# A change to a kernel

A Trainium2 kernel in Tile. Each change is traced through the code before it is run; then its result is given, and at the end why.

## The inputs

From the reference program:

~~~python
D_MODEL = 1024
BATCH = 1
SEQ = 256
DEPTH = 1
N_META = 16
GDN_HEADS = 8
GDN_DK = 128
GDN_DV = 128
CONV_WIDTH = 4
CHUNK = 64
ATT_HEADS = 8
ATT_KV_HEADS = 2
ATT_HD = 128
ATT_GROUP = ATT_HEADS // ATT_KV_HEADS
IDX_HEADS = 8
IDX_HD = 64
TOPK_MAX = 256
Q_BLOCK = 128
ROPE_THETA = 10000.0
D_FF = 4 * D_MODEL
EPS = 1e-6
GDN_QK_W = GDN_HEADS * GDN_DK
GDN_V_W = GDN_HEADS * GDN_DV
ATT_Q_W = ATT_HEADS * ATT_HD
ATT_KV_W = ATT_KV_HEADS * ATT_HD
SPLITS = (GDN_QK_W, GDN_QK_W, GDN_V_W, GDN_V_W, GDN_HEADS, GDN_HEADS,
          ATT_Q_W, ATT_KV_W, ATT_KV_W, IDX_HEADS * IDX_HD, IDX_HD, IDX_HEADS,
          D_MODEL, D_MODEL)
N_IN = sum(SPLITS)
GRID_W = 64
CTX_LEN = 256
N_HEADS = 8
HEAD_DIM = D_MODEL // 16
QK_W = N_HEADS * 2 * HEAD_DIM
V_W = N_HEADS * 2 * HEAD_DIM
ATTN_SCALE = HEAD_DIM ** -0.5
ROT_FREQS = HEAD_DIM // 4
ROPE_BASE = 10000.0
LAMBDA_STD = 0.1
F_GROUPS = 4
F_GROUP_DIM = D_MODEL // 8
F_W = F_GROUPS * F_GROUP_DIM
Q_OFF = 0
K_OFF = Q_OFF + QK_W
def setup_inputs(seed=0):
    out = dict(first_inputs(seed))
    for name, value in second_inputs(seed + 1).items():
        if name != "x":
            out[name + "_2"] = value
    return out
def setup_inputs(seed=0):
    import zlib
    import numpy as np
    out = dict(_drawn_inputs(seed))
    spreads = {}
    factors = {'gdn_norm': 3.819,
     'post_mix_norm': 3.606,
     'pre_mlp_norm': 4.044,
     'post_mlp_norm': 4.626,
     'ctx_2': 3.254,
     'b_mod_2': 4.923,
     'norm1_g_2': 8.0,
     'norm2_g_2': 8.0,
     'lam_q1_2': 64.0,
     'lam_k1_2': 8.0,
     'lam_q2_2': 8.0,
     'lam_k2_2': 7.838,
     'subln_g_2': 44.262,
     'b_router_group_2': 8.0,
     'b_router_expert_2': 25.706,
     'final_g_2': 23.389}
    for name, (base, spread) in spreads.items():
        noise = np.random.default_rng([zlib.crc32(name.encode()), seed]).standard_normal(out[name].shape)
        drawn = base * np.exp(spread * noise) if base else spread * noise
        out[name] = __import__('jax').numpy.asarray(drawn.astype(out[name].dtype))
    for name, factor in factors.items():
        out[name] = (out[name] * factor).astype(out[name].dtype)
    return out
~~~

## The kernel

This version passes the check below. Parts that the changes do not touch are left out, as marked.

~~~python
import math
from contextlib import ExitStack, nullcontext
import numpy as np
import concourse.bacc as bacc
import concourse.bass as bass
import concourse.tile as tile
from concourse import mybir
from concourse.bass_utils import run_bass_kernel_spmd
F32 = mybir.dt.float32
F32R = mybir.dt.float32r
I32 = mybir.dt.int32
AF = mybir.ActivationFunctionType
OP = mybir.AluOpType
AX = mybir.AxisListType
D = 1024
KT = 8
NM = 16
S = 256
T = NM + S
NH = 8
EPS = 1e-6
NEG = -1e30
SENT = -3e38
TOPK = 64
TOK = [(16, 128), (144, 128), (0, 16)]
def consts_np():
# ... lines 27 to 37 left out
    c["m32"] = np.tile(m32, (4, 1))
    def rotm(block, half):
        r = np.zeros((128, 128), f)
        for b in range(0, 128, block):
            for i in range(half):
                r[b + i + half, b + i] = -1.0
                r[b + i, b + i + half] = 1.0
        return r
# ... lines 46 to 48 left out
    def tables(dim, reps):
        inv = (f(10000.0) ** (-np.arange(0, dim, 2, dtype=f) / f(dim))).astype(f)
        ang = (np.arange(T, dtype=f)[:, None] * inv[None, :]).astype(f)
        a = np.tile(ang.T, (2 * reps, 1))
        return np.cos(a).astype(f), np.sin(a).astype(f)
# ... lines 54 to 60 left out
    a = np.tile(ang.T, (2, 1))
# ... lines 62 to 72 left out
    c["iota"] = np.tile(np.arange(1000, 1064, dtype=f), (128, 1))
    c["pri"] = np.tile(np.arange(4, 0, -1, dtype=f), (128, 1))
    c["j9"] = np.tile(np.arange(9, dtype=f), (128, 1))
    c["r64"] = np.tile(np.repeat(np.arange(0, 192, 64, dtype=f), 16), (128, 1))
    c["eid"] = np.tile(np.tile(np.arange(16, dtype=f), 3), (128, 1))
    c["pri12"] = np.tile(np.arange(12, 0, -1, dtype=f), (128, 1))
    return c
def pack(parts):
    off, o = {}, 0
    for k, v in parts.items():
        off[k] = (o, v.shape[1])
        o += v.shape[1]
    return np.ascontiguousarray(np.concatenate(list(parts.values()), axis=1)), off
def cols(v):
    return np.ascontiguousarray(v.reshape(-1, 128).T)
def slabs(w, m=2):
    k, n = w.shape
    return np.ascontiguousarray(
        w.reshape(k // 128, 128, n // (128 * m), m, 128).transpose(2, 1, 3, 0, 4))
# ... lines 92 to 151 left out
class Build:
    def __init__(self, tc, A, offs, out, dbg):
        self.tc, self.nc, self.A, self.out = tc, tc.nc, A, out
        self.o1, self.o2, self.o3, self.ov = offs
        self.nraw, self.cached, self.nsm = 0, None, 999
        self.dbg = dbg or (lambda *a: None)
    def C(self, k):
        if k == "ident":
            return self.identm
        if k in self.o1:
            o, w = self.o1[k]
            return self.c1[:, o:o + w]
        if k in self.o3:
            o, w = self.o3[k]
            return self.c3[:, o:o + w]
        o, w = self.o2[k]
        return self.c2[:, o:o + w]
    def V(self, k, j=0, w=1):
        o, _ = self.ov[k]
        return self.vec[:, o + j:o + j + w]
    def T(self, shape, name, dt=F32):
        return self.mo.tile(shape, dt, name=name)
    def tab(self, shape, name):
        n = int(np.prod(shape[1:]))
        o = self.tabs[:, self.ntab:self.ntab + n]
        self.ntab += n
        return self.shaped(o, shape[1:])
    def small(self, shape, name):
        n = int(np.prod(shape[1:]))
        if self.nsm + n > 272:
            self.sm, self.nsm = self.R([128, 272], "small"), 0
        o = self.sm[:, self.nsm:self.nsm + n]
        self.nsm += n
        return self.shaped(o, shape[1:])
    def slot(self, tag, name, shape=(KT, S), dt=F32):
        w = KT * T if tag[0] == "b" else KT * S
        t = self.sl.tile([128, w], dt, name=name, tag=tag, bufs=1)
        n = int(np.prod(shape))
        assert n <= w, (tag, name, shape)
        t = t[:, :n]
        return self.shaped(t, shape)
    @staticmethod
    def shaped(t, shape):
        if len(shape) == 1:
            return t
        names = "abcd"[:len(shape)]
        return t.rearrange("p (%s) -> p %s" % (" ".join(names), " ".join(names)),
                           **dict(zip(names[:-1], shape[:-1])))
    AHEAD = 85
    GROUPS = {}
# ... lines 202 to 212 left out
    def R(self, shape, tag, bufs=2, dt=F32):
        if tag not in self.GROUPS:
            return self.rot.tile(shape, dt, name=tag, tag=tag, bufs=bufs)
        t, b, w = self.GROUPS[tag]
        n = int(np.prod(shape[1:]))
        assert n <= w, (tag, shape)
        o = self.rot.tile([128, w], dt, name=tag, tag=t, bufs=b)[:shape[0], :n]
        return self.shaped(o, shape[1:])
    BANKS = {"d": 2, "g": 3, "r": 3}
    def P(self, tag):
        return self.ps.tile([128, 512], F32, name=tag, tag=tag, bufs=self.BANKS[tag])
    def load(self, src, shape):
        self.nraw += 1
        raw = self.slot(("s9", "s10")[self.nraw % 2], "raw", shape)
        self.nc.sync.dma_start(raw, src)
        return raw
    def parts(self):
        return ("s11", "s12") if self.nraw % 2 else ("s13", "s14")
    def wparts(self, src):
        m, kts = src.shape[1:3]
        with self.tc.high_priority(self.AHEAD):
            raw = self.load(src, (m, kts, 128))
            ws = []
            for j, tag in enumerate(self.parts()):
                w = self.slot(tag, "w", (2, m // 2, kts, 128), F32R)
                self.split(w[:, 0], w[:, 1], raw[:, j * (m // 2):(j + 1) * (m // 2)], self.nc.vector)
                ws += [(w[:, 0, i], w[:, 1, i]) for i in range(m // 2)]
        return ws
    def wmoving(self, src):
        nc = self.nc
        with self.tc.high_priority(self.AHEAD):
            raw = self.load(src, (2, KT, 128))
            wh, wl = [self.slot(tag, "w", (2, KT, 128), F32R) for tag in self.parts()]
            for j in range(2):
                self.split(wh[:, j], wl[:, j], raw[:, j], nc.vector)
        return wh, wl
    def slab(self, name, n):
        src = self.A[name]
        m = src.shape[2]
        if self.cached is None or self.cached[0] != (name, n // m):
            self.cached = (name, n // m), self.wparts(src[n // m])
        return self.cached[1][n % m]
    def ws(self, ps, w, x, ts, m=128, first=True, last=True, kts=KT):
        nc = self.nc
        wh, wl = w
        xh, xl = x
        for k in range(kts):
            nc.tensor.matmul(ps, wh[:, k, :m], xh[:, k, ts], start=first and k == 0, stop=False)
            nc.tensor.matmul(ps, wl[:, k, :m], xh[:, k, ts], start=False, stop=False)
        for k in range(kts):
            nc.tensor.matmul(ps, wh[:, k, :m], xl[:, k, ts], start=False, stop=last and k == kts - 1)
    def split(self, h, l, src, eng=None):
        nc = self.nc
        nc.scalar.activation(h, src, AF.Copy)
        (eng or nc.gpsimd).tensor_tensor(l, src, h.bitcast(F32), op=OP.subtract)
    def either(self, k):
        return self.nc.gpsimd if k % 2 else self.nc.vector
    def stats(self, tag, cols=3):
        st = self.P(tag)
        self.nc.tensor.matmul(st[:, :cols], self.zcol.to_broadcast([128, 128]), self.ones[:, :cols],
                              start=True, stop=False)
        return st
    def sumsq(self, st, x, tiles, k, eng=None, alone=KT):
        nc = self.nc
        sq = self.R([128, x.shape[1]], "nt")
# ... lines 278 to 282 left out
        if k % 4 == 3 or k >= alone - 1:
            for i in reversed(range(len(tiles))):
                t0, n = tiles[i]
                nc.tensor.matmul(st[:n, i:i + 1], self.sq[:, t0:t0 + n], self.ones[:, 0:1], start=False,
                                 stop=k == KT - 1 and i == 0)
    def rstd(self, st, nt, dim, eps):
        nc = self.nc
        v = self.R([128, 4], "rv")
        nc.vector.tensor_scalar(v[:, :nt], st[:, :nt], 1.0 / dim, eps, op0=OP.mult, op1=OP.add)
        r = self.R([128, 4], "rr")
        nc.gpsimd.tensor_tensor(r[:, :nt], v[:, :nt], self.mhalf[:, 0:1].to_broadcast([128, nt]), op=OP.pow)
        return r
    def rstd_bcast(self, st, tiles, dim, eps, tag="g"):
        nc = self.nc
        r = self.rstd(st, len(tiles), dim, eps)
        rb = self.P(tag)
        for i, (t0, n) in enumerate(tiles):
            ins = nc.tensor.transpose(rb[:, t0:t0 + n], r[:n, i:i + 1].to_broadcast([n, 128]), self.C("ident")[:n, :n])
        self.bcast = ins.ins
        return rb
# ... lines 303 to 309 left out
        self.mhalf = self.T([128, 1], "mhalf")
# ... lines 311 to 328 left out
        st = self.stats("g")
# ... lines 330 to 341 left out
    def proj(self, name, j=0, toff=0, m=128):
        ps = self.P("d")
        w = self.slab("w1", W1[name] + j)
        o = ps[:m, :T - toff]
        self.ws(o, w, (self.xh, self.xl), slice(toff, T), m)
        return o
    def gdn_inputs(self):
        nc = self.nc
        V = self.V
# ... lines 351 to 383 left out
        nc.scalar.activation(ab, ab, AF.Exp, scale=-1.0)
# ... lines 385 to 457 left out
        for _ in index:
            pass
    def square_sums(self, g, sq):
        nc = self.nc
        n = T if g < 2 else S
        pq = self.P("g")
        for j in range(4):
            nc.tensor.matmul(pq[32 * j:32 * j + 32, :n], self.ones[:, 0:32], sq[:, j, :n], start=True, stop=True)
        s4 = self.R([128, T], "nt")
        nc.scalar.activation(s4[:, :n], pq[:, :n], AF.Copy)
        for i, (t0, m) in enumerate(TOK[:3 if g < 2 else 2]):
            c = i * 16 + 4 * g
            t0 -= T - n
            nc.tensor.matmul(self.ss[:m, c:c + 4], s4[:, t0:t0 + m], self.C("ident")[:, ::32], start=True, stop=True)
    def tr_v(self, h, v2):
        nc = self.nc
        pt = self.P("g")
        for i, (t0, n) in enumerate(TOK):
            nc.tensor.transpose(pt[:n, i * 128:(i + 1) * 128], v2[:, t0:t0 + n], self.C("ident"))
            o = self.vb[:, i, h] if i < 2 else self.vbm[:, h]
            nc.scalar.activation(o, pt[:n, i * 128:(i + 1) * 128], AF.Copy, scale=self.cV[:n, i, h:h + 1])
    def tr_k(self, h):
        nc = self.nc
        pt = self.P("g")
        for i, (t0, n) in enumerate(TOK):
            if i == 1:
                continue
            nc.tensor.transpose(pt[:n, i * 128:(i + 1) * 128], self.k2[:, h, t0:t0 + n], self.C("ident"))
            o = self.kt[:, h] if i < 2 else self.ktm[:, h]
            nc.scalar.activation(o, pt[:n, i * 128:(i + 1) * 128], AF.Copy, scale=self.cT[:n, i, h:h + 1])
# ... lines 488 to 509 left out
    def gdn_prep(self):
        nc = self.nc
        C = self.C
# ... lines 513 to 519 left out
        for i in range(2):
            t0 = TOK[i][0]
            for hb in range(0, NH, 4):
# ... lines 523 to 526 left out
                E = self.R([128, 4, 128], "E", 2)
# ... lines 528 to 568 left out
    def gdn_inverse(self):
        nc = self.nc
        L, TT, TL = self.L, self.TT, self.TL
        C = self.C
# ... lines 573 to 629 left out
        Y = self.P("g")
# ... lines 631 to 634 left out
        Ys = self.R([128, 16, 32], "Ys", 1)
# ... lines 636 to 638 left out
        Z = self.P("g")
# ... lines 640 to 647 left out
        Y = self.P("g")
        Ys = self.R([128, 16, 32], "Ys", 1)
        Z = self.P("g")
# ... lines 651 to 666 left out
        for i in range(2):
            Y = self.P("g")
# ... lines 669 to 673 left out
            Z = self.P("g")
# ... lines 675 to 729 left out
        nc.vector.tensor_scalar(v, v, EPS, None, op0=OP.add)
# ... lines 731 to 751 left out
    def rope(self, ps, out, rot, cos, sin, n):
        nc = self.nc
        raw = self.R([128, T], "rraw", 2)
        nc.scalar.activation(raw[:, :n], ps, AF.Copy)
        rp = self.P("r")
        nc.tensor.matmul(rp[:, :n], rot, raw[:, :n], start=True, stop=True)
        t = self.R([128, T], "rt", 2)
        nc.vector.tensor_tensor(t[:, :n], rp[:, :n], sin, op=OP.mult)
        nc.gpsimd.tensor_tensor(raw[:, :n], raw[:, :n], cos, op=OP.mult)
        nc.gpsimd.tensor_tensor(out, raw[:, :n], t[:, :n], op=OP.add)
    def index_queries(self):
        C = self.C
        m = self.slot("s7", "dsa", (1792,))
        self.iqT = m[:, 0:1024].rearrange("p (a b) -> p a b", a=4)
        self.av = m[:, 1024:1792].rearrange("p (a b c) -> p a b c", a=3, b=2)
        m = self.early[:, 0:4 * T].rearrange("p (a b) -> p a b", a=4)
        self.akT, self.bias = m[:, 0:2], m[:, 2:4]
        for j in range(4):
            self.rope(self.proj("iq", j, NM), self.iqT[:, j], C("roti"), C("cosi")[:, NM:], C("sini")[:, NM:], S)
    def dsa_inputs(self):
        nc = self.nc
        C = self.C
# ... lines 774 to 833 left out
        def transposed(lg, i, ptA, ptM, ptB):
            pt = self.P("r")
            nc.tensor.transpose(pt[:, 0:128], lg[:, 16:144], self.C("ident"))
            nc.tensor.transpose(pt[:16, 256:384], lg[:, 0:16], self.C("ident"))
            if i == 1:
                nc.tensor.transpose(pt[:, 128:256], lg[:, 144:272], self.C("ident"))
                nc.scalar.activation(ptB, pt[:, 128:256], AF.Copy)
            nc.scalar.activation(ptA[:, i], pt[:, 0:128], AF.Copy)
            nc.vector.tensor_copy(ptM[:, i], pt[:16, 256:384])
# ... lines 843 to 864 left out
    def zgate(self):
        nc = self.nc
        self.z2 = self.slot("s5", "z2")
        for h in range(NH):
            ps = self.proj("gz", h, NM)
            nc.scalar.activation(self.z2[:, h], ps, AF.Tanh, scale=0.5)
            nc.vector.scalar_tensor_tensor(self.z2[:, h], self.z2[:, h], 1.0, ps, op0=OP.add, op1=OP.mult)
    def gates(self):
        nc = self.nc
        self.ga, self.gb = self.slot("s8", "ga"), self.slot("s2", "gb")
        for name, g in (("gta", self.ga), ("gtb", self.gb)):
            for k in range(KT):
                ps = self.proj(name, k, NM)
                nc.scalar.activation(g[:, k], ps, AF.Tanh, scale=0.5)
        next(self.mods)
# ... lines 880 to 898 left out
        st = self.tot = self.stats("r", 2)
# ... lines 900 to 904 left out
    def gated_sum(self, h, l, a, tb, pb):
        nc = self.nc
        b = self.R([128, S], "mb", 2)
        nc.vector.scalar_tensor_tensor(b, tb, 1.0, pb[:, :S], op0=OP.add, op1=OP.mult)
        nc.vector.tensor_tensor(a, a, b, op=OP.add)
        self.split(h, l, a)
    REAL = [(0, 128), (128, 128)]
    def add_normed(self, h, res, x, tot, gain, eps=EPS, late=False):
        nc = self.nc
        rb = self.rstd_bcast(tot, self.REAL, D, eps)
        st = self.stats("r", 2)
        for k in range(KT):
            t = self.R([128, S], "ma", 2)
            nc.vector.scalar_tensor_tensor(t, x[:, k], self.V(gain, k), rb[:, :S], op0=OP.mult, op1=OP.mult)
            eng = nc.gpsimd if k in (1, 3) or k % 2 and not late else nc.vector
            eng.tensor_tensor(h[:, k], res[:, k], t, op=OP.add)
            self.sumsq(st, h[:, k], self.REAL, k, alone=4 if late else KT)
        return st
# ... lines 923 to 942 left out
        acc = [self.P(t) for t in "gggr"]
# ... lines 944 to 963 left out
        def down(fb):
            for n in range(8):
                if (fb, n) in ((1, 4), (2, 2), (2, 7)):
                    next(self.mods)
                self.ws(acc[n // 2][:, (n % 2) * S:(n % 2 + 1) * S], self.slab("wdn", fb * 8 + n),
                        us[fb % 2], al, first=False, last=fb == 3 and n % 2 == 1)
# ... lines 970 to 980 left out
    def modulation(self):
        nc = self.nc
        V = self.V
# ... lines 984 to 997 left out
        M = lambda part, c: mod[:, part * 8:part * 8 + 8, c]
# ... lines 999 to 1004 left out
        def loaded(r):
            raws = []
            for j in range(2):
                s = ("b0", "s4", "s3")[(r * 2 + j) % 3] if r < 4 else ("s4", "s6")[j]
                raws.append(self.slot(s, "wmod", (4, 4, 128)))
                nc.sync.dma_start(raws[j], self.A["wmod"][r, j])
            return lambda k: raws[k // 4][:, :, k % 4]
# ... lines 1012 to 1054 left out
    def modulated(self, x, tot, c, h, l, meanwhile=None):
        nc = self.nc
        rb = self.rstd_bcast(tot, self.REAL, D, EPS)
        if meanwhile:
            with self.tc.issue_after(self.bcast):
                meanwhile()
        for k in range(KT):
            t = self.R([128, S], "mb", 2)
            nc.vector.scalar_tensor_tensor(t, x[:, k], self.a1[:, c, k:k + 1], rb[:, :S], op0=OP.mult, op1=OP.mult)
            nc.scalar.activation(h[:, k], t, AF.Identity, bias=self.sh1(k, c), scale=1.0)
            nc.vector.scalar_tensor_tensor(l[:, k], t, self.sh1(k, c), h[:, k].bitcast(F32), op0=OP.add,
                                           op1=OP.subtract)
    def ctx_in(self):
        ctxT = self.slot("s7", "ctxT")
        self.nc.scalar.dma_start(ctxT, self.A["ctxT"])
        tot = self.stats("r", 2)
        for k in range(KT):
            self.sumsq(tot, ctxT[:, k], self.REAL, k)
        self.cx = self.slot("b1", "cxh", dt=F32R), self.slot("b2", "cxl", dt=F32R)
        self.modulated(ctxT, tot, 1, *self.cx)
        self.kc, self.vc = self.slot("s7", "kc"), self.slot("s8", "vc", (2, 1024))
        self.v = [self.vc[:, 0], self.vc[:, 1]]
    def keys(self, x, out, rope):
        for h in range(NH):
            ps = self.P("d")
            w = self.slab("w2", 8 + h)
            with self.tc.issue_after(self.bcast) if h >= 7 and not rope else nullcontext():
                self.ws(ps[:, :S], w, x, slice(0, S))
            if rope:
                self.rope2(ps, out[:, h])
            else:
                self.nc.scalar.activation(out[:, h], ps[:, :S], AF.Copy)
    def rope2(self, ps, out):
        C = self.C
        self.rope(ps[:, :S], out, C("rotx"), C("cosx"), C("sinx"), S)
# ... lines 1090 to 1132 left out
    def attention(self):
        nc = self.nc
        V = self.V
# ... lines 1136 to 1148 left out
        def probs(h, i):
            st = self.R([128, 8], "ast", 4)
            ps = [self.P("r"), self.P("r")]
            for n, kk in enumerate((self.kc, self.kl)):
                for c in range(2):
                    p = slice(64 * c, 64 * c + 64)
                    nc.tensor.matmul(ps[c][:, n * S:(n + 1) * S], self.qT[p, h, i * 128:(i + 1) * 128], kk[p, h],
                                     start=True, stop=True)
            pr = []
            for c in range(2):
                nc.vector.tensor_reduce(st[:, c:c + 1], ps[c], axis=AX.X, op=OP.max)
                nc.vector.tensor_scalar(st[:, 2 + c:3 + c], st[:, c:c + 1], -sc, None, op0=OP.mult)
                e = self.R([128, 512], "pe", 4)
                nc.scalar.activation(e, ps[c], AF.Exp, bias=st[:, 2 + c:3 + c], scale=sc,
                                     accum_out=st[:, 4 + c:5 + c])
                pr.append(e)
            nc.vector.reciprocal(st[:, 6:8], st[:, 4:6])
            nc.vector.tensor_tensor(st[:, 7:8], st[:, 7:8], nlam, op=OP.mult)
# ... lines 1167 to 1169 left out
        def transposed(pr):
            pt = self.P("g")
            for kt in range(4):
                nc.tensor.transpose(pt[:, kt * 128:(kt + 1) * 128], pr[:, kt * 128:(kt + 1) * 128], self.C("ident"))
            aT = self.R([128, 512], "aT", 2)
            nc.scalar.activation(aT, pt, AF.Copy)
            return aT
        def heads(aT, h):
            po = self.P("g")
            for kt in range(4):
                nc.tensor.matmul(po[:, :128], aT[:, kt * 128:(kt + 1) * 128],
                                 self.v[kt][:, h * 128:(h + 1) * 128], start=kt == 0, stop=kt == 3)
            sq = self.R([128, 128], "osq2", 2)
            s = self.R([128, 4], "oss2", 3)
            nc.scalar.activation(sq, po[:, :128], AF.Square, accum_out=s[:, 0:1])
            nc.vector.tensor_scalar(s[:, 1:2], s[:, 0:1], 1.0 / 128, EPS, op0=OP.mult, op1=OP.add)
            nc.gpsimd.tensor_tensor(s[:, 2:3], s[:, 1:2], self.mhalf, op=OP.pow)
            o = self.R([128, 128], "on", 3)
            nc.vector.tensor_scalar(o, po[:, :128], s[:, 2:3], None, op0=OP.mult)
            return o
        def out(o, h, i):
            pt = self.P("g")
            nc.tensor.transpose(pt[:, :128], o, self.C("ident"))
            ts = slice(i * 128, (i + 1) * 128)
            nc.scalar.activation(ah[:, h, ts], pt[:, :128], AF.Copy, scale=sub)
            nc.vector.scalar_tensor_tensor(al[:, h, ts], pt[:, :128], sub, ah[:, h, ts].bitcast(F32), op0=OP.mult,
                                           op1=OP.subtract)
        N = len(units)
        pr, aT, on = {}, {}, {}
        for u in range(N + 3):
            if u < N:
                pr[u] = probs(*units[u])
            if 1 <= u <= N:
                aT[u - 1] = transposed(pr.pop(u - 1))
            if 2 <= u <= N + 1:
                on[u - 2] = heads(aT.pop(u - 2), units[u - 2][0])
            if u >= 3:
                out(on.pop(u - 3), *units[u - 3])
        self.att = (ah, al)
    def fourier(self, f, g):
        nc = self.nc
        C = self.C
# ... lines 1212 to 1215 left out
        G = [self.R([128, 256], "fG") for i in range(2)]
# ... lines 1217 to 1222 left out
        for i in range(2):
            nc.tensor.matmul(ps[:, :S], G[i][:, 0:128], cn[:, i], start=i == 0, stop=False)
            nc.tensor.matmul(ps[:, :S], G[i][:, 128:256], sn[:, i], start=False, stop=i == 1)
        nc.scalar.activation(fh[:, g], ps[:, :S], AF.Copy)
        nc.vector.tensor_tensor(fl[:, g], ps[:, :S], fh[:, g].bitcast(F32), op=OP.subtract)
    def merge2(self):
        nc = self.nc
        al = slice(0, S)
        mh, ml = self.slot("b3", "m2h", dt=F32R), self.slot("b4", "m2l", dt=F32R)
        for k in range(KT):
            if k % 4 == 0:
                pf = []
                for j in range(4):
                    ps = self.P("d")
                    self.ws(ps[:, :S], self.slab("wfo", k + j), self.fo, al, kts=4)
                    a = self.R([128, S], "ma", 2)
                    nc.vector.scalar_tensor_tensor(a, self.gf2[:, k + j], 1.0, ps[:, :S], op0=OP.add, op1=OP.mult)
                    pf.append(a)
            pa = self.P("d")
            self.ws(pa[:, :S], self.slab("wao", k), self.att, al)
            self.gated_sum(mh[:, k], ml[:, k], pf[k % 4], self.ga2[:, k], pa)
        st = self.tot = self.stats("r", 42)
        self.xh, self.xl = self.slot("s4", "xh", (2, D), F32R), self.slot("s2", "xl", (2, D), F32R)
        for k in range(KT):
            ps = self.P("d")
            self.ws(ps[:, :S], self.slab("wao", 8 + k), (mh, ml), al)
            h = self.h[:, k]
            nc.vector.scalar_tensor_tensor(h, ps[:, :S], self.hg1[:, k:k + 1], h, op0=OP.mult, op1=OP.add)
            for i in range(2):
                nc.tensor.matmul(st[:, 2 + i * 20:22 + i * 20], h[:, i * 128:(i + 1) * 128], self.wr[:, k], start=False,
                                 stop=False)
            self.sumsq(st, h, self.REAL, k, nc.vector if k > 3 else nc.gpsimd)
            pt = self.P("g")
            for i in range(2):
# ... lines 1257 to 1261 left out
    def router_weights(self):
        nc = self.nc
        wr = self.R([128, KT, 20], "ma")
        nc.scalar.dma_start(wr, self.A["wr"])
        pb = self.P("g")
        for k in range(KT):
            nc.tensor.matmul(pb[:, :20], self.sh2(k).to_broadcast([128, 128]), wr[:, k], start=k == 0,
                             stop=k == KT - 1)
        self.lgb = self.tab([128, 20], "lgb")
        nc.vector.tensor_tensor(self.lgb, pb[:, :20], self.V("brt", 0, 20), op=OP.add)
        self.wr = self.tab([128, KT, 20], "wra")
        nc.vector.tensor_tensor(self.wr, wr, self.a2[:, :, None].to_broadcast([128, KT, 20]), op=OP.mult)
    def route(self):
        nc = self.nc
        C = self.C
        R = self.small
        tt = lambda o, a, b, op: nc.vector.tensor_tensor(o, a, b, op=op)
        ts = lambda o, a, s1, s2, op0, op1=None: (
            nc.vector.tensor_scalar(o, a, s1, None, op0=op0) if op1 is None
            else nc.vector.tensor_scalar(o, a, s1, s2, op0=op0, op1=op1))
        red = lambda o, a, op: nc.vector.tensor_reduce(o, a, axis=AX.X, op=op)
        r = R([128, 2], "rs")
        nc.vector.tensor_copy(r, self.rstd(self.tot, 2, D, EPS)[:, :2])
        lg = R([128, 2, 20], "lg2")
        for i in range(2):
# ... lines 1287 to 1290 left out
        def onehot(name, x):
            mx, s, oh = R([128, 10], name + "m"), R([128, 10], name + "s"), R([128, 10, 4], name)
            red(mx, x, OP.max)
            tt(oh, x, bc4(mx), OP.is_equal)
            tt(oh, oh, pri, OP.mult)
            red(s, oh, OP.max)
            tt(oh, pri, bc4(s), OP.is_equal)
            return mx, oh
# ... lines 1299 to 1314 left out
        nc.tensor.matmul(pc[:, 0:16], C("trius"), sel[:, 0], start=True, stop=True)
        nc.tensor.matmul(pc[:, 16:32], C("trius"), sel[:, 1], start=True, stop=False)
        nc.tensor.matmul(pc[:, 16:32], self.ones, sel[:, 0], start=False, stop=True)
        ranked = nc.vector.scalar_tensor_tensor(self.rk, pc[:, 0:32].rearrange("p (i e) -> p i e", i=2), 1000.0,
                                                sel, op0=OP.add, op1=OP.mult)
        self.ranked = ranked.ins
        self.r2 = r
        yield
        pn = self.P("r")
        nc.tensor.matmul(pn[:, 0:16], self.ones, sel[:, 0], start=True, stop=False)
        nc.tensor.matmul(pn[:, 0:16], self.ones, sel[:, 1], start=False, stop=True)
        mg = m1.rearrange("p (i g) -> p i g", i=2)
        eg = R([128, 2, 4], "egr")
# ... lines 1328 to 1349 left out
        F, cr = R([128, 3, 16], "Fc"), self.small([128, 3, 16], "cr3")
# ... lines 1351 to 1377 left out
    def order(self, cnt):
# ... lines 1379 to 1383 left out
        down = lambda x: x[:, :, None].to_broadcast([128, 12, 12])
        key, place, ids = self.small([128, 12], "key"), self.small([128, 12], "plc"), self.small([128, 12], "ids")
        nc.vector.scalar_tensor_tensor(key, cnt, 16.0, self.C("pri12"), op0=OP.mult, op1=OP.add)
        t, M = self.R([128, 12, 12], "mx7"), self.R([128, 12, 12], "mx8")
# ... lines 1388 to 1390 left out
        tt(t, M, across(eid), OP.mult)
        red(ids, t)
        self.ids = self.T([128, 12], "idi", I32)
        nc.vector.tensor_copy(self.ids, ids)
        rgs = self.small([128, 2, 2, 12], "rgs")
        for a in range(2):
# ... lines 1397 to 1418 left out
    def extra_cols(self):
        nc = self.nc
        w = self.R([128, 2, 2, 1], "xw", 2)
        t = self.R([128, 4, 16], "rgt")
        nc.vector.tensor_tensor(t, self.rg.rearrange("p a i e -> p (a i) e"),
                                self.oe[:, 0:1, :].to_broadcast([128, 4, 16]), op=OP.mult)
        nc.vector.tensor_reduce(w.rearrange("p a i e -> p (a i e)"), t, axis=AX.X, op=OP.add)
        nc.vector.tensor_scalar(w[:, 0], w[:, 0], self.rj[:, 0:1], None, op0=OP.subtract)
        return w
    BLOCKS = ([12], [13], [14], [15], [6, 7], [8, 9], [0], [0, 5], [1], [2], [3], [4], [10, 11])
    def gate_cols(self, n):
        return [self.rg[:, 1, :, e] if n < 4 else self.gto[:, :, e] for e in self.BLOCKS[n]]
    def onehots(self, n):
        m = min(2, len(self.BLOCKS) - n)
        if n < 4:
            return self.equal(self.rk[:, :, 12 + n:12 + n + m], 64)
        return self.equal(self.rkb[:, :, 2 * (n - 4):2 * (n - 4 + m)], 32)
    def equal(self, rk, w):
        m = rk.shape[2]
        Q = self.R([128, 2, m * w], "xQ", dt=F32R)
        self.nc.vector.tensor_tensor(Q.rearrange("p i (a s) -> p i a s", a=m),
                                     self.C("iota")[:, None, None, :w].to_broadcast([128, 2, m, w]),
                                     rk[:, :, :, None].to_broadcast([128, 2, m, w]), op=OP.is_equal)
        return Q
    def norms(self, Q):
        nc = self.nc
        m = Q.shape[2]
        ps = self.P("r")
        for i in range(2):
            nc.tensor.matmul(ps[:m, 0:1], Q.bitcast(F32)[:, i], self.r2[:, i:i + 1], start=i == 0, stop=i == 1)
        r = self.R([128, 1], "ns", 2)
        nc.vector.tensor_copy(r[:m], ps[:m, 0:1])
        return r
    def per_slot(self, Q, b, cols=None):
        nc = self.nc
        pp = self.P("r")
        F = Q.bitcast(F32)
        for i in range(2):
            for p in (0, 64):
                nc.tensor.matmul(pp[p:p + 64, i * 128:(i + 1) * 128], F[:, i, 64 * b:64 * b + 64], self.C("ident"),
                                 start=True, stop=True)
        PT = self.R([128, 256], "xPT", dt=F32R)
        nc.scalar.activation(PT, pp[:, 0:256], AF.Copy)
        return PT, None if cols is None else self.slot_gates(Q, b, cols, pp)
    def slot_gates(self, Q, b, cols, pp=None):
        nc = self.nc
        F = Q.bitcast(F32)
        pp = self.P("r") if pp is None else pp
        w = 64 // len(cols)
        for j, c in enumerate(cols):
            for i in range(2):
                nc.tensor.matmul(pp[w * j:w * j + w, 256:257], F[:, i, 64 * b + w * j:64 * b + w * j + w],
                                 c[:, i:i + 1], start=i == 0, stop=i == 1)
        g = self.R([64, 1], "gs", 4)
        nc.vector.tensor_copy(g, pp[:64, 256:257])
        return g
    def rows(self, Q, r):
# ... lines 1476 to 1478 left out
        for j in range(2):
            ps = self.P("r")
            for i in range(2):
                for t in (self.xh, self.xl):
                    nc.tensor.matmul(ps[:m], Q[:, i], t[:, i, j * 512:(j + 1) * 512],
                                     start=i == 0 and t is self.xh, stop=i == 1 and t is self.xl)
            for h in range(2):
                x = self.R([128, 256], "xs")
                nc.scalar.activation(x[:m], ps[:m, h * 256:(h + 1) * 256], AF.Copy, scale=r[:m])
                xs.append(x)
        return xs
    def modulated_slots(self, xs, b):
        nc = self.nc
        p = slice(64 * b, 64 * b + 64)
        bank = self.P("r").rearrange("p (k s) -> p k s", k=KT)
        for k in range(KT):
            nc.tensor.transpose(bank[:, k], xs[k // 2][p, k % 2 * 128:k % 2 * 128 + 128], self.C("ident")[p, p])
        X = self.R([128, KT, 64], "xX")
        wide = lambda x: x[:, :, None].to_broadcast([128, KT, 64])
        nc.vector.tensor_tensor(X, bank, wide(self.a2), op=OP.mult)
        nc.vector.tensor_tensor(X, X, wide(self.mod[:, 24:32, 0]), op=OP.add)
        return X
    EW = ("s7", "s8", "s0", "s1", "b0", "s6", "b2", "b1", "s5", "s3", "s9", "s10", "s11", "s12", "s13", "s14", "b3",
          "b4", "s15")
    def expert_weights(self, es, js):
        ws = [[] for e in es]
        for j in js:
            for w, e in zip(ws, es):
                t = self.slot(self.EW[self.new % len(self.EW)], "ew", (2048,))
                self.new += 1
                src = self.A["we"][e, j] if isinstance(e, int) else (
                    self.A["we"][bass.ds(e, 1), j].rearrange("o p n -> (o p) n"))
                self.nc.sync.dma_start(t, src)
                w.append(self.shaped(t, (2, 2, 512) if j < 4 else (2, 1024)))
        return ws
    def expert_in(self, ws, X):
        nc = self.nc
        gu = self.P("d")
        m = 64 // len(ws)
        for k in range(KT):
            for b, w in enumerate(ws):
                for j in range(2):
                    p = 64 * j + m * b
                    nc.tensor.matmul(gu[p:p + m], X[:, k, m * b:m * b + m], w[k // 2][:, k % 2, j], start=k == 0,
                                     stop=k == KT - 1)
        return gu
    def expert_act(self, gu, gs):
        nc = self.nc
        a = self.R([64, 512], "xa")
        nc.scalar.activation(a, gu[0:64], AF.Tanh, scale=0.5)
        nc.vector.scalar_tensor_tensor(a, a, 1.0, gu[0:64], op0=OP.add, op1=OP.mult)
        nc.vector.scalar_tensor_tensor(a, a, gs, gu[64:128], op0=OP.mult, op1=OP.mult)
        return a
    def expert_mid(self, a):
        nc = self.nc
        pt = self.P("r")
        for c in range(4):
            nc.tensor.transpose(pt[:, c * 64:(c + 1) * 64], a[:, c * 128:(c + 1) * 128], self.C("ident")[:64, :64])
        aT = self.R([128, 4, 64], "xaT")
        nc.scalar.activation(aT, pt[:, 0:256].rearrange("p (c s) -> p c s", c=4), AF.Copy)
        return aT
    def expert_out(self, aT, ws):
        nc = self.nc
        y = self.P("d")
        m = 64 // len(ws)
        for c in range(4):
            for b, w in enumerate(ws):
                for j in range(2):
                    p = 64 * j + m * b
                    nc.tensor.matmul(y[p:p + m], aT[:, c, m * b:m * b + m],
                                     w[c // 2][:, c % 2, j * 512:(j + 1) * 512], start=c == 0, stop=c == 3)
        nc.vector.tensor_tensor(self.yg, y, self.g2b, op=OP.mult)
        lo, hi = slice(0, 64), slice(64, 128)
        Ys = []
        for a_, b_ in ((lo, hi), (hi, lo)):
            Y = self.R([128, 512], "xY", dt=F32R)
            nc.scalar.activation(Y[a_], self.yg[a_], AF.Copy)
            nc.vector.tensor_tensor(Y[b_], self.yg[a_], Y[a_].bitcast(F32), op=OP.subtract)
            Ys.append(Y)
        return Ys
    def expert_add(self, Ys, PT, first=False, last=True):
        for i in range(2):
            for j in range(2):
                self.nc.tensor.matmul(self.acc[2 * i + j], PT[:, i * 128:(i + 1) * 128], Ys[j], start=first,
                                      stop=last)
    def tokens(self):
        nc = self.nc
        idr = self.R([128, 128], "idr", dt=F32R)
        nc.scalar.activation(idr, self.C("ident"), AF.Copy)
        self.acc = [self.P(t) for t in "gggr"]
        for i in range(2):
            for j in range(2):
                for x in (self.xh, self.xl):
                    nc.tensor.matmul(self.acc[2 * i + j], idr, x[:, i, j * 512:(j + 1) * 512], start=x is self.xh,
                                     stop=False)
    def moe(self):
        nc = self.nc
        self.tokens()
        route = self.route()
        next(route)
        self.final_rows()
        IN, OUT = range(4), range(4, 6)
        N = len(self.BLOCKS)
        Q = self.onehots(0)
        xs = self.rows(Q, self.norms(Q))
        X = self.modulated_slots(xs, 0)
        a = Ys = PT1 = None
        ids, wins, wouts = {}, {}, {}
        for e in range(N + 1):
            if e < N:
                new = [x for x in self.BLOCKS[e] if x not in ids]
                for x in new:
                    ids[x] = x if x >= 12 else nc.values_load(
                        self.ids[0:1, x:x + 1], engines=(mybir.EngineType.SP,), min_val=0, max_val=11)
                wins.update(zip(new, self.expert_weights([ids[x] for x in new], IN)))
            if e == 0:
                next(route)
            if e < N:
                PT, g = self.per_slot(Q, e % 2, self.gate_cols(e))
                if e % 2 and e + 1 < N:
                    Q = self.onehots(e + 1)
                    xs = self.rows(Q, self.norms(Q))
                if e == 0:
                    X1 = self.modulated_slots(xs, 1)
                gu = self.expert_in([wins[x] for x in self.BLOCKS[e]], X)
                if e == 0:
                    X = X1
            before = a
            if e < N:
                a = self.expert_act(gu, g)
            if e >= 2:
                self.expert_add(Ys, PT2, last=False)
            if e:
                aT = self.expert_mid(before)
            if 0 < e < N - 1:
                X = self.modulated_slots(xs, (e + 1) % 2)
            if e == 0:
                next(route)
            if e:
                new = [x for x in self.BLOCKS[e - 1] if x not in wouts]
                wouts.update(zip(new, self.expert_weights([ids[x] for x in new], OUT)))
                Ys = self.expert_out(aT, [wouts[x] for x in self.BLOCKS[e - 1]])
            PT2, PT1 = PT1, PT
        self.expert_add(Ys, PT2)
        self.fg = self.slot(self.EW[(self.new + 7) % len(self.EW)], "fg", (D,))
        nc.sync.dma_start(self.fg, self.A["fg"].to_broadcast([128, D]))
    def moe_rest(self):
        tc, nc = self.tc, self.nc
        n = nc.values_load(self.eji[0:1, 9:10], min_val=0, max_val=9)
        with tc.If(n > 0):
            y = self.slot(self.EW[(self.new + 6) % len(self.EW)], "y", (4, 512))
            for j in range(4):
                nc.vector.tensor_copy(y[:, j], self.acc[j])
            with tc.For_i(0, n):
                e = nc.values_load(self.eji[0:1, 0:1], engines=(mybir.EngineType.SP,), min_val=0, max_val=15)
                w = self.expert_weights([e], range(6))[0]
                extra = self.extra_cols()
                Q = self.equal(extra[:, 0], 64)
                PT, g = self.per_slot(Q, 0, [extra[:, 1, :, 0]])
                X = self.modulated_slots(self.rows(Q, self.norms(Q)), 0)
                a = self.expert_act(self.expert_in([w], X), g)
                self.expert_add(self.expert_out(self.expert_mid(a), [w[4:]]), PT, first=True)
                for j in range(4):
                    nc.vector.tensor_tensor(y[:, j], y[:, j], self.acc[j], op=OP.add)
                for t, w in ((self.oe, 9), (self.rj, 9), (self.eji, 9)):
                    tmp = self.R([128] + list(t.shape[1:]), "sh%s%d" % (t.dtype, len(t.shape)), 1, t.dtype)
                    nc.vector.tensor_copy(tmp, t)
                    nc.vector.tensor_copy(t[:, 0:w - 1], tmp[:, 1:w])
            for j in range(4):
                nc.vector.tensor_copy(self.acc[j], y[:, j])
    def finish(self):
        nc = self.nc
        acc = self.acc
        rs, os = [], []
        for i in range(2):
            st = self.R([128, 4], "fst", 2)
            for j in range(2):
                sq = self.R([128, 512], "xY")
                nc.scalar.activation(sq, acc[2 * i + j], AF.Square, scale=D ** -0.5, accum_out=st[:, j:j + 1])
            nc.vector.scalar_tensor_tensor(st[:, 2:3], st[:, 0:1], EPS, st[:, 1:2], op0=OP.add, op1=OP.add)
            nc.gpsimd.tensor_tensor(st[:, 3:4], st[:, 2:3], self.mhalf, op=OP.pow)
            rs.append(st[:, 3:4])
            o = self.slot(("s4", "s2")[i], "o", (D,))
            for j in range(2):
                js = slice(j * 512, (j + 1) * 512)
                nc.vector.tensor_tensor(o[:, js], acc[2 * i + j], self.fg[:, js], op=OP.mult)
            os.append(o)
        for i in range(2):
            o = os[i]
            for j in range(2):
                js = slice(j * 512, (j + 1) * 512)
                if j:
                    nc.scalar.activation(o[:, js], o[:, js], AF.Copy, scale=rs[i])
                else:
                    nc.vector.tensor_scalar(o[:, js], o[:, js], rs[i], None, op0=OP.mult)
                (nc.sync if j else nc.scalar).dma_start(self.out[i * 128:(i + 1) * 128, js], o[:, js])
    def final_rows(self):
        nc = self.nc
        self.g2b, self.yg = self.rot.tile([128, 512], F32, name="g2b", tag="g2b", bufs=1), self.spare
        pg = self.P("r")
        for j in range(2):
            for c in range(4):
                nc.tensor.matmul(pg[64 * j:64 * j + 64, c * 128:(c + 1) * 128],
                                 self.g2c(4 * j + c).to_broadcast([128, 64]), self.C("ident"), start=True, stop=True)
        nc.scalar.activation(self.g2b, pg, AF.Copy)
    def run(self):
        tc, nc = self.tc, self.nc
        A = self.A
        with ExitStack() as ctx:
            en = ctx.enter_context
            self.mo = en(tc.tile_pool(name="mo", bufs=1))
            self.rot = en(tc.tile_pool(name="rot", bufs=2))
            self.sl = en(tc.tile_pool(name="sl", bufs=1))
            self.ps = en(tc.tile_pool(name="ps", bufs=1, space=bass.MemoryType.PSUM))
            self.setup()
            self.norm1()
            self.tabs, self.ntab = self.rot.tile([128, 532], F32, name="tabs", tag="tab", bufs=1), 0
# ... lines 1696 to 1703 left out
            self.gdn_out(*y, self.z2)
            self.dbg("yg", y[0].bitcast(F32))
            self.dbg("yd", d[0].bitcast(F32))
            self.mods = self.modulation()
            self.gates()
            self.branches(y, d)
            self.mlp_in()
            self.keys(self.cx, self.kc, False)
            self.mlp()
            self.dbg("x1", self.h)
# ... lines 1714 to 1717 left out
            self.tabs, self.ntab = self.rot.tile([128, 532], F32, name="tabs2", tag="tab", bufs=1), 0
# ... lines 1719 to 1724 left out
            self.dbg("x2", self.h)
            self.new = 0
            self.moe()
            self.moe_rest()
            self.finish()
def kernel(**inputs):
    arrays, offs = layout({k: np.asarray(v) for k, v in inputs.items()})
    nc = bacc.Bacc("TRN2", target_bir_lowering=False, num_devices=1)
    aps = {n: nc.dram_tensor(n + "_in", v.shape, mybir.dt.from_np(v.dtype), kind="ExternalInput").ap()
           for n, v in arrays.items()}
    out = nc.dram_tensor("out_0_dram", [S, D], F32, kind="ExternalOutput").ap()
    with tile.TileContext(nc, schedule_with_timeline_sim=True) as tc:
        Build(tc, aps, offs, out, None).run()
    r = run_bass_kernel_spmd(nc, [{n + "_in": v for n, v in arrays.items()}], core_ids=[0])
    return r.results[0]["out_0_dram"].reshape(1, S, D)
~~~

## The check

Each version is built for the chip and then run in the instruction-level simulator with its race detector on. The run must end, and the outputs must be finite and agree with the reference within bounds. A version can fail by a data race, a semaphore race, a deadlock, NaN or inf, wrong values, a read of memory that it has not written, or a refusal by the build. The simulator fills memory that was never written with NaN and refuses most reads of bytes that still belong to an earlier tile. Tile gives a tile its slot at its first write; tiles of one tag take their slots in the order in which the code first writes them, while other ready work may be reordered; a deadlock over slots is found when the kernel is built. The race detector takes semaphore waits and drains, with what follows from them, as order. Queue order serves between TensorE's matmuls and transposes, except in the row-tile case below; on another engine it does not order a compute instruction's write after an earlier compute instruction's read, whatever the distance. It also counts as data races, when nothing orders them, two engines on one PSUM bank and 32-partition quadrant, reads included; two matmuls from different row tiles of one tiling mode into one bank and quadrant; and two Pool instructions in which different Q7 cores both read or both write the same 16 partitions, the cores being counted from each operand's start partition. A wait on an engine's compute instruction covers its earlier compute instructions. Most reads of SBUF or PSUM bytes last written under another tensor's name are refused, padding included.

## Change 1, to the kernel above

~~~diff
--- before.py
+++ after.py
@@ -1519,12 +1519,13 @@
             for b, w in enumerate(ws):
                 for j in range(2):
                     p = 64 * j + m * b
-                    nc.tensor.matmul(gu[p:p + m], X[:, k, m * b:m * b + m], w[k // 2][:, k % 2, j], start=k == 0,
-                                     stop=k == KT - 1)
+                    ins = nc.tensor.matmul(gu[p:p + m], X[:, k, m * b:m * b + m], w[k // 2][:, k % 2, j],
+                                           start=k == 0, stop=k == KT - 1)
+        self.taken = ins.ins
         return gu
-    def expert_act(self, gu, gs):
-        nc = self.nc
-        a = self.R([64, 512], "xa")
+    def expert_act(self, gu, gs, a=None):
+        nc = self.nc
+        a = self.R([64, 512], "xa") if a is None else a
         nc.scalar.activation(a, gu[0:64], AF.Tanh, scale=0.5)
         nc.vector.scalar_tensor_tensor(a, a, 1.0, gu[0:64], op0=OP.add, op1=OP.mult)
         nc.vector.scalar_tensor_tensor(a, a, gs, gu[64:128], op0=OP.mult, op1=OP.mult)
@@ -1537,16 +1538,24 @@
         aT = self.R([128, 4, 64], "xaT")
         nc.scalar.activation(aT, pt[:, 0:256].rearrange("p (c s) -> p c s", c=4), AF.Copy)
         return aT
-    def expert_out(self, aT, ws):
+    def expert_sum(self, aT, ws, third=None):
         nc = self.nc
         y = self.P("d")
         m = 64 // len(ws)
         for c in range(4):
-            for b, w in enumerate(ws):
-                for j in range(2):
-                    p = 64 * j + m * b
-                    nc.tensor.matmul(y[p:p + m], aT[:, c, m * b:m * b + m],
-                                     w[c // 2][:, c % 2, j * 512:(j + 1) * 512], start=c == 0, stop=c == 3)
+            if c == 3 and third:
+                with self.tc.issue_after(ins.ins):
+                    after = third()
+            with self.tc.issue_after(after) if c == 3 and third else nullcontext():
+                for b, w in enumerate(ws):
+                    for j in range(2):
+                        p = 64 * j + m * b
+                        ins = nc.tensor.matmul(y[p:p + m], aT[:, c, m * b:m * b + m],
+                                               w[c // 2][:, c % 2, j * 512:(j + 1) * 512], start=c == 0, stop=c == 3)
+        return y
+    def expert_out(self, aT, ws):
+        nc = self.nc
+        y = self.expert_sum(aT, ws)
         nc.vector.tensor_tensor(self.yg, y, self.g2b, op=OP.mult)
         lo, hi = slice(0, 64), slice(64, 128)
         Ys = []
@@ -1559,8 +1568,20 @@
     def expert_add(self, Ys, PT, first=False, last=True):
         for i in range(2):
             for j in range(2):
-                self.nc.tensor.matmul(self.acc[2 * i + j], PT[:, i * 128:(i + 1) * 128], Ys[j], start=first,
-                                      stop=last)
+                ins = self.nc.tensor.matmul(self.acc[2 * i + j], PT[:, i * 128:(i + 1) * 128], Ys[j], start=first,
+                                            stop=last)
+        return ins.ins
+    def expert_end(self, y, PT):
+        nc = self.nc
+        F = PT.bitcast(F32)
+        for c in range(2):
+            cs = slice(256 * c, 256 * c + 256)
+            nc.vector.tensor_tensor(self.yg[:, cs], y[:, cs], self.g2b[:, cs], op=OP.mult)
+            for i in range(2):
+                for j in range(2):
+                    p = slice(64 * j, 64 * j + 64)
+                    nc.tensor.matmul(self.acc[2 * i + j][:, cs], F[p, i * 128:(i + 1) * 128], self.yg[p, cs],
+                                     start=False, stop=True)
     def tokens(self):
         nc = self.nc
         idr = self.R([128, 128], "idr", dt=F32R)
@@ -1584,7 +1605,7 @@
         X = self.modulated_slots(xs, 0)
         a = Ys = PT1 = None
         ids, wins, wouts = {}, {}, {}
-        for e in range(N + 1):
+        for e in range(N - 1):
             if e < N:
                 new = [x for x in self.BLOCKS[e] if x not in ids]
                 for x in new:
@@ -1619,7 +1640,27 @@
                 wouts.update(zip(new, self.expert_weights([ids[x] for x in new], OUT)))
                 Ys = self.expert_out(aT, [wouts[x] for x in self.BLOCKS[e - 1]])
             PT2, PT1 = PT1, PT
-        self.expert_add(Ys, PT2)
+        weights = lambda d, e, js: d.update(zip(
+            [x for x in self.BLOCKS[e] if x not in d],
+            self.expert_weights([ids[x] for x in self.BLOCKS[e] if x not in d], js)))
+        e = N - 1
+        for x in self.BLOCKS[e]:
+            if x not in ids:
+                ids[x] = nc.values_load(self.ids[0:1, x:x + 1], engines=(mybir.EngineType.SP,), min_val=0, max_val=11)
+        weights(wins, e, IN)
+        PT, g = self.per_slot(Q, e % 2, self.gate_cols(e))
+        aT = self.expert_mid(a)
+        gu = self.expert_in([wins[x] for x in self.BLOCKS[e]], X)
+        weights(wouts, e - 1, OUT)
+        a = self.expert_act(gu, g, self.slot("s4", "xaz", (512,))[:64])
+        before = Ys
+        with self.tc.issue_after(self.taken):
+            Ys = self.expert_out(aT, [wouts[x] for x in self.BLOCKS[e - 1]])
+            self.expert_add(before, PT2, last=False)
+        aT = self.expert_mid(a)
+        weights(wouts, e, OUT)
+        y = self.expert_sum(aT, [wouts[x] for x in self.BLOCKS[e]], lambda: self.expert_add(Ys, PT1, last=False))
+        self.expert_end(y, PT)
         self.fg = self.slot(self.EW[(self.new + 7) % len(self.EW)], "fg", (D,))
         nc.sync.dma_start(self.fg, self.A["fg"].to_broadcast([128, D]))
     def moe_rest(self):
@@ -1649,29 +1690,33 @@
     def finish(self):
         nc = self.nc
         acc = self.acc
-        rs, os = [], []
-        for i in range(2):
-            st = self.R([128, 4], "fst", 2)
-            for j in range(2):
-                sq = self.R([128, 512], "xY")
-                nc.scalar.activation(sq, acc[2 * i + j], AF.Square, scale=D ** -0.5, accum_out=st[:, j:j + 1])
-            nc.vector.scalar_tensor_tensor(st[:, 2:3], st[:, 0:1], EPS, st[:, 1:2], op0=OP.add, op1=OP.add)
-            nc.gpsimd.tensor_tensor(st[:, 3:4], st[:, 2:3], self.mhalf, op=OP.pow)
-            rs.append(st[:, 3:4])
-            o = self.slot(("s4", "s2")[i], "o", (D,))
-            for j in range(2):
-                js = slice(j * 512, (j + 1) * 512)
-                nc.vector.tensor_tensor(o[:, js], acc[2 * i + j], self.fg[:, js], op=OP.mult)
-            os.append(o)
-        for i in range(2):
-            o = os[i]
-            for j in range(2):
-                js = slice(j * 512, (j + 1) * 512)
-                if j:
-                    nc.scalar.activation(o[:, js], o[:, js], AF.Copy, scale=rs[i])
-                else:
-                    nc.vector.tensor_scalar(o[:, js], o[:, js], rs[i], None, op0=OP.mult)
-                (nc.sync if j else nc.scalar).dma_start(self.out[i * 128:(i + 1) * 128, js], o[:, js])
+        sq = [self.R([128, 512], "xY") for n in range(4)]
+        st = [self.R([128, 4], "fst", 2) for i in range(2)]
+        o = [self.slot(t, "o", (2, 512)) for t in ("s4", "s2")]
+        fg = self.fg.rearrange("p (j c) -> p j c", j=2)
+        square = lambda i, j: nc.scalar.activation(sq[2 * i + j], acc[2 * i + j], AF.Square, scale=D ** -0.5,
+                                                   accum_out=st[i][:, j:j + 1])
+        def rstd(i):
+            nc.vector.scalar_tensor_tensor(st[i][:, 2:3], st[i][:, 0:1], EPS, st[i][:, 1:2], op0=OP.add, op1=OP.add)
+            nc.gpsimd.tensor_tensor(st[i][:, 3:4], st[i][:, 2:3], self.mhalf, op=OP.pow)
+        def out(i, j, eng):
+            eng.dma_start(self.out[i * 128:(i + 1) * 128, j * 512:(j + 1) * 512], o[i][:, j])
+        scaled = lambda i, j: nc.vector.scalar_tensor_tensor(o[i][:, j], acc[2 * i + j], st[i][:, 3:4], fg[:, j],
+                                                             op0=OP.mult, op1=OP.mult)
+        square(0, 0)
+        nc.vector.tensor_copy(o[1][:, 1], acc[3])
+        nc.vector.scalar_tensor_tensor(sq[3], acc[3], 1.0 / D, o[1][:, 1], op0=OP.mult, op1=OP.mult,
+                                       accum_out=st[1][:, 1:2])
+        square(0, 1)
+        rstd(0)
+        square(1, 0)
+        nc.vector.tensor_tensor(o[0][:, 0], acc[0], fg[:, 0], op=OP.mult)
+        rstd(1)
+        nc.scalar.activation(o[0][:, 0], o[0][:, 0], AF.Copy, scale=st[0][:, 3:4])
+        out(0, 0, nc.sync)
+        for i, j, eng in ((0, 1, nc.scalar), (1, 0, nc.sync), (1, 1, nc.scalar)):
+            scaled(i, j)
+            out(i, j, eng)
     def final_rows(self):
         nc = self.nc
         self.g2b, self.yg = self.rot.tile([128, 512], F32, name="g2b", tag="g2b", bufs=1), self.spare
~~~

### Trace

1. The diff, hunk by hunk.
   - `expert_in`: keeps the last matmul as `self.taken`; same `gu` bank, tag "d".
   - `expert_act`: takes an optional `a`, [64, 512].
   - `expert_out` is divided: `expert_sum` writes `y` (tag "d") and can run `third` before c == 3; `expert_out` keeps the `yg` and `Ys` part.
   - `expert_add` returns its last instruction.
   - `expert_end` is new: `yg` by column halves, then fp32 matmuls of 64 rows into `self.acc`.
   - `moe`: the loop becomes `range(N - 1)`, and a written-out tail follows. It uses tags "xPT", "xaT", "xY", the EW slots and a new tile "xaz" on tag "s4".
   - `finish`: four "xY" tiles, two "fst", "o" on "s4" and "s2", reordered arithmetic and stores.

2. Does the tail pair the right experts with the right one-hots? `BLOCKS` has 13 entries, so N = 13 and the loop runs e = 0..11.
   - First trip, e = 0: `before` is None, nothing is added, and PT1 becomes PT(0). At e = 6 the add uses Ys(4) with PT2 = PT(4).
   - At e = 11, `Q = self.onehots(12)` is made, since 12 < 13. X becomes `modulated_slots(xs, 0)`, because 11 < 12. `a` is that of block 11 and Ys that of block 10. The rotation leaves PT2 = PT(10) and PT1 = PT(11).
   - The tail has e = 12: `per_slot(Q, 0, ...)` gives PT(12), `expert_mid(a)` treats block 11, and `before` = Ys(10) goes with PT2. Ys(11) goes with PT1, and `y` of block 12 goes with PT. Every pairing is right.

3. Are the weight slots still reached in a possible order? There are 16 distinct experts, so 96 tiles over the 19 names of `EW`. The tail loads wins for 10 and 11 as tiles 82..89, wouts for 4 as 90 and 91, and wouts for 10 and 11 as 92..95. Tile 92 replaces 73 and tile 95 replaces 76. These are wins of experts 3 and 4, read by `expert_in` at e = 10 and e = 11. All earlier occupants have their readers before the tail, and the load order equals the old one. "s4" is not in `EW`. The weight rotation makes no cycle.

4. `expert_end` uses 64-row operands: do two row tiles meet in one bank? For j = 0, `p` is 0:64 and the output is `acc[2 * i]`. For j = 1, `p` is 64:128 and the output is `acc[2 * i + 1]`. The four banks are distinct, so each bank sees only one 64-row tile position here, for both c. The earlier adds into those banks use all 128 rows, which is another tiling mode. `per_slot` writes the transposed one-hot into both `p` = 0 and 64, so both halves of F hold it, and `yg` holds column half j on rows 64j..64j+63. The values are right, and both operands are fp32.

5. Do the accumulation bits hold? `tokens` opens each of the four banks with `start=x is self.xh` over 512 columns and 128 partitions. The Trainium skill's PSUM page says that a matmul without the first flag adds where the bit is set. `expert_end` has start=False and therefore adds; `stop=True` has no effect on the bits. This place is sound.

6. Do the `issue_after` edges close a loop on TensorE? In `expert_sum` the c == 2 matmuls are traced before `third`, whose adds follow `ins.ins`; the c == 3 matmuls then follow the last add. The adds need Ys(11), traced earlier, and nothing in Ys(11) needs `y` of block 12. In the tail, the adds and `expert_out` follow `self.taken`, the last `expert_in` matmul of block 12, which needs only X, weights and a free "d" bank. No circle shows here.

7. The new tile: `a = self.expert_act(gu, g, self.slot("s4", "xaz", (512,))[:64])`. Who holds "s4" at that time? `merge2` has `self.xh, self.xl = self.slot("s4", "xh", (2, D), F32R), self.slot("s2", "xl", (2, D), F32R)`, and `slot` allocates with `bufs=1`. So "s4" has one place, and xh lies in it when `moe` begins. The printed lines of `moe` do not reassign `self.xh`.

8. When does xh have its last reader? `tokens` reads it at the start of `moe`. `rows` reads it through `for t in (self.xh, self.xl)` and `t[:, i, j * 512:(j + 1) * 512]`; its last call within `moe` is at e = 11, before the tail. That alone would free "s4" in time. But `moe_rest` comes after `moe` and contains `X = self.modulated_slots(self.rows(Q, self.norms(Q)), 0)` inside `tc.For_i(0, n)`. These instructions are built whether or not n is 0 at run time, and they read the same `self.xh`. The last accessor of xh is thus in `moe_rest`.

9. Can xaz wait for that accessor? A tile's release depends on all its accessors, so the first write of xaz (`nc.scalar.activation(a, gu[0:64], AF.Tanh, scale=0.5)`) needs the matmuls of `rows` in the conditional block to be done. Those stand behind `nc.vector.tensor_copy(y[:, j], self.acc[j])` and the block's entry, later in program order. `self.acc` at that copy includes `expert_end`, which needs `y`, which needs `expert_mid(a)`, which reads xaz. The chain is xaz → release of xh → block of `moe_rest` → acc → `expert_end` → xaz. It is a circle, and the block is scheduled as a unit that cannot be moved ahead of the tail.

10. Does the old code show the same demand? Before the change "s4" was next claimed by "o" in `finish`, after `moe_rest`; the release could come first. That difference is what the moved claim removes. Were the slot instead handed over early, `rows` would read bytes of another tile, but a release that counts all accessors excludes that.

11. `finish` in brief. The first writes of the "xY" tiles go sq[0], sq[3], sq[1], sq[2], all write-only results, so each is free at once; the buffer count of "xY" is in left-out lines. `st[1][:, 1:2]` comes from acc[3] squared over D, and `st[1][:, 0:1]` from `square(1, 0)` before `rstd(1)`. The product with fg and the scale are equal to the old ones. Reads of one acc bank by ScalarE and VectorE are on bank-tracked tiles. GpSimd touches only SBUF. No fault appears here.

12. Weighing: pairing, row tiles, flags, weights and the output stage hold as far as printed. The tile on "s4" is claimed while xh still has readers in `moe_rest`, and that circle does not depend on schedule or data. The forecast is that the build finds a deadlock over slots. A read of another tile's bytes is the distant second possibility, if the slot were given up early.

Verdict before the run: it deadlocks (chance of passing: 5 in 100).

### Result

The version deadlocked.

~~~text
DeadlockException: Deadlock detected!
Tile xaz_12344 (needed by I-12345, InstActivation from kernel.py::1529) is waiting for a slot of tag 's4' of pool 'sl' (bufs=1); all of that tag's slots are held by xh_10446.
If the tiles on a line above must be live at the same time, raise bufs= for their tag or give some of them another tag.
  line 1781, in kernel: with tile.TileContext(nc, schedule_with_timeline_sim=True) as tc:
~~~

## Trying a fix

Step 9 found it: xaz_12344, first written by I-12345, the Tanh at kernel.py::1529, waits for the sole "s4" slot, held by xh_10446. "s3" suits: its occupant, EW tile 85, is last read by the `expert_in` that fills `gu`, and nothing claims it later.

~~~diff
--- before.py
+++ after.py
@@ -1653,5 +1653,5 @@
         gu = self.expert_in([wins[x] for x in self.BLOCKS[e]], X)
         weights(wouts, e - 1, OUT)
-        a = self.expert_act(gu, g, self.slot("s4", "xaz", (512,))[:64])
+        a = self.expert_act(gu, g, self.slot("s3", "xaz", (512,))[:64])
         before = Ys
         with self.tc.issue_after(self.taken):
~~~

The Tanh already needs the finished `gu`, so waiting for tile 85's readers adds no circle. The last tiles, 92 to 95, take EW places 16, 17, 18 and 0; `moe_rest` takes 1 to 7 and fg 8, so place 9 stays free. 512 of 2048 columns fit. A second fault may still sit in the reordered tail, `expert_end` or `finish`, which the build had not passed. Chance of passing: 84 in 100.

The patched version stopped with an error in the simulator.

~~~text
RuntimeError: I-12410: start=False matmul into g_10772 outside an open accumulation group in that PSUM bank (none started, already stopped, or the data belongs to another group): missing start=True?
~~~

### A second try, on top of the first

The first fault is gone: the build now finds its slots, and a fault it hid shows in the simulator. I-12410 is a matmul with start=False into g_10772, a "g" bank outside an open group. Counting one number per tile or instruction onward from I-12345 gives 12405 to 12408 for the c == 0 matmuls of `expert_end`, 12409 for the second product, and 12410 for the first c == 1 matmul, into `acc[0]`. The change's `start=False, stop=True)` closes each bank's group at c == 0; c == 1 then continues it with start=False. Steps 4 and 5 missed this. Here `stop=c == 1` lets only the last matmul per bank stop; `start=True` would drop the sum's bits. `mlp` likewise stops only at a bank's second half.

~~~diff
--- before.py
+++ after.py
@@ -1582,5 +1582,5 @@
                     p = slice(64 * j, 64 * j + 64)
                     nc.tensor.matmul(self.acc[2 * i + j][:, cs], F[p, i * 128:(i + 1) * 128], self.yg[p, cs],
-                                     start=False, stop=True)
+                                     start=False, stop=c == 1)
     def tokens(self):
         nc = self.nc
~~~

Each of the four banks now gets one matmul at c == 0 that leaves its group open and one at c == 1 that closes it. The adds before them already pass last=False, and the half-bank stop in `mlp` passes the same check. No tile, byte or order changes. What remains open is `finish`, with its reordered reads of `acc` and its accumulator output on VectorE, and the race detector's view of the tail. Chance of passing: 85 in 100.

The patched version passed the check.

The run confirms that both hunks together pass; it was not run on a chip. Moving xaz to "s3" cures the deadlock; `stop=c == 1` only quiets the group check, since the trailing flag leaves the sums unchanged. Nothing is given up: the change's order and tail stay. By the count of the slots, place 1, "s8", would have served xaz too, but that was not run. That the half-bank stop belongs to `mlp` is a guess, its def line being left out.

## Why change 1 failed

The deciding rule is Tile's: a slot is released after all accessors of its tile, so a reader in a conditional block traced later counts whatever `n` is. Before the change "s4" was next claimed by "o" in `finish`, after `moe_rest`.

The second rule is that of the simulator's group check: under it a matmul with start=False needs an open group in its bank, and a stop closes it for all columns on the quadrants it writes. The earlier `expert_add` covered a whole bank with each matmul, so its last stop had nothing after it. The Trainium skill's PSUM page says that the last-matmul flag has no observable effect on hardware.

On a chip. The build stops while the instructions are being ordered, so no program exists and nothing reaches a chip.

The trace in hindsight. Step 9 decided the deadlock, resting on steps 7 and 8. Recounted: N is 13, 96 weight tiles on 19 names, tile 92 after 73 and tile 95 after 76 all hold. Step 5 is right that `stop=True` does not touch the bits, but its "This place is sound" is false for the check, and so is step 12 where it lets the flags hold. The pass of the patched version, which keeps the `expert_end` row tiles, the `issue_after` edges and the new `finish`, settles the questions of steps 4, 6 and 11 in the simulator. Step 11 left the "xY" buffer count to unprinted lines.

To carry over. When a change puts a new tile on a tag whose slots are all held, find every access, read or write, to the tile whose slot it would take in all code traced later, conditional blocks included, and check whether any of them depends on the new tile. When a change splits the last start=False matmul of a group over the columns of one bank, let only the last piece stop the group, so that the simulator's check finds the group open for each piece.
